# Split SiLU-multiply with four persistent tiles, in-place SiLU, split opening loads and a closing nop with manual dependencies

A Trainium2 kernel in Tile, reviewed for correctness before it was run.

## The reference

~~~python
import numpy as np
def setup_inputs():
    batch, seq, dim = (32, 512, 2048)
    return {'x': np.random.randn(batch, seq, dim).astype(np.float32)}
def reference(x: np.ndarray) -> np.ndarray:
    half_dim = x.shape[-1] // 2
    x1, x2 = (x[..., :half_dim].copy(), x[..., half_dim:].copy())
    silu_x1 = x1 * (1 / (1 + np.exp(-x1)))
    return (silu_x1 * x2).astype(np.float32)
import numpy as _np_drawn
_drawn = setup_inputs
def setup_inputs():
    _np_drawn.random.seed(145520721)
    return _drawn()
~~~

## The kernel before

This version passed the check below.

~~~python
from contextlib import ExitStack
import concourse.bass as bass
import concourse.tile as tile
from concourse import bass_utils, mybir
from concourse._compat import with_exitstack
def issue_ahead_of_the_first_barrier(nc):
    head, body = nc.main_func.blocks[:2]
    load = next(ins for ins in body.instructions if type(ins).__name__ == "InstDMACopy")
    at = next(
        j for j, ins in enumerate(head.instructions)
        if ins.engine == load.engine and type(ins).__name__ == "InstDrain"
    )
    body.instructions = [ins for ins in body.instructions if ins.name != load.name]
    head.instructions = head.instructions[:at] + [load] + head.instructions[at:]
@with_exitstack
def tile_split_silu_mul_kernel(
    ctx: ExitStack,
    tc: tile.TileContext,
    x: bass.AP,
    out: bass.AP,
):
    nc = tc.nc
    P = nc.NUM_PARTITIONS
    x_flat = x.flatten_outer_dims()
    out_flat = out.flatten_outer_dims()
    num_rows, in_cols = x_flat.shape
    half = in_cols // 2
    dt = x_flat.dtype
    K = 8
    KC_EDGE = 2
    KS = 4
    OPENING = [
        (slice(0, None, 4), slice(0, 2)),
        (slice(2, None, 4), slice(0, 4)),
        (slice(2, None, 4), slice(4, None)),
        (slice(0, None, 4), slice(2, None)),
        (slice(1, None, 2), slice(None)),
    ]
    PLAN = [K] * (num_rows // (P * K))
    in_pool = ctx.enter_context(tc.tile_pool(name="in_pool", bufs=2))
    out_pool = ctx.enter_context(tc.tile_pool(name="out_pool", bufs=2))
    plan = []
    row = 0
    for k in PLAN:
        plan.append((row, k))
        row += P * k
    assert row == num_rows
    n_tiles = len(plan)
    def view(flat, i):
        row0, k = plan[i]
        return flat[row0:row0 + P * k].rearrange("(p k) d -> p k d", k=k)
    nc.at_finalize(issue_ahead_of_the_first_barrier)
    ctx.enter_context(tc.manual_schedule())
    loaded = {}
    def load(i):
        xt = in_pool.tile([P, K, in_cols], dt, name="xt")
        nc.sync.dma_start(out=xt[:, :plan[i][1], :], in_=view(x_flat, i))
        loaded[i] = xt
    def silu(ot, xt, c, ce):
        nc.scalar.activation(
            out=ot[:, c:ce, :],
            in_=xt[:, c:ce, :half],
            func=mybir.ActivationFunctionType.Silu,
        )
    def mul(ot, xt, c, ce):
        nc.vector.tensor_mul(
            out=ot[:, c:ce, :],
            in0=ot[:, c:ce, :],
            in1=xt[:, c:ce, half:],
        )
    load(0)
    load(1)
    for i in range(n_tiles):
        xt = loaded.pop(i)
        ov = view(out_flat, i)
        ot = out_pool.tile([P, K, half], dt, name="ot")
        if i < n_tiles - 1:
            kc = KC_EDGE if i == 0 else K
            for c in range(0, K, kc):
                silu(ot, xt, c, c + kc)
                mul(ot, xt, c, c + kc)
            for ps, ks in OPENING if i == 0 else [(slice(None), slice(None))]:
                nc.scalar.dma_start(out=ov[ps, ks], in_=ot[ps, ks])
            if i + 2 < n_tiles:
                load(i + 2)
            continue
        for c in range(0, K, KS):
            silu(ot, xt, c, c + KS)
            mul(ot, xt, c, c + KS)
        for c in range(0, K, KS):
            nc.scalar.dma_start(out=ov[:, c:c + KS], in_=ot[:, c:c + KS])
_INS = ['x']
_OUTS = [((32, 512, 1024), 'float32')]
def kernel(**inputs):
    import numpy as _np
    import concourse.bacc as _bacc
    import concourse.tile as _tile
    from concourse import mybir as _mybir
    from concourse.bass_utils import run_bass_kernel_spmd as _run
    nc = _bacc.Bacc("TRN2", target_bir_lowering=False, num_devices=1)
    arrays, args = {}, []
    for name in _INS:
        a = _np.ascontiguousarray(inputs[name])
        if a.dtype.kind in "iu":
            a = a.astype(_np.int64)
        arrays[f"in_{name}_dram"] = a
        args.append(nc.dram_tensor(f"in_{name}_dram", a.shape, _mybir.dt.from_np(a.dtype), kind="ExternalInput").ap())
    for i, (shape, dtype) in enumerate(_OUTS):
        dt = _mybir.dt.from_np(_np.dtype(dtype))
        args.append(nc.dram_tensor(f"out_{i}_dram", shape, dt, kind="ExternalOutput").ap())
    with _tile.TileContext(nc) as tc:
        tile_split_silu_mul_kernel(tc, *args)
    r = _run(nc, [arrays], core_ids=[0])
    got = tuple(r.results[0][f"out_{i}_dram"] for i in range(len(_OUTS)))
    return got[0]
~~~

## The change

The kernel streams 16 blocks of 1024 rows through two fixed input tiles and two fixed output tiles, applying SiLU in place on the left half of the input and multiplying by the right half into the output tile. The hand move of the first load ahead of the barrier is dropped. Instead, the first two blocks are loaded in halves from the sync and scalar queues, the first block is computed in four pieces, and the last block is computed and stored in three. A `nop` on the sync engine takes dependencies on the late DMAs and the last multiply, so that most closing waits are met while the last store is still in flight.

~~~diff
--- before.py
+++ after.py
@@ -1,18 +1,13 @@
 from contextlib import ExitStack
 import concourse.bass as bass
 import concourse.tile as tile
-from concourse import bass_utils, mybir
+from concourse import mybir
 from concourse._compat import with_exitstack
-def issue_ahead_of_the_first_barrier(nc):
-    head, body = nc.main_func.blocks[:2]
-    load = next(ins for ins in body.instructions if type(ins).__name__ == "InstDMACopy")
-    at = next(
-        j for j, ins in enumerate(head.instructions)
-        if ins.engine == load.engine and type(ins).__name__ == "InstDrain"
-    )
-    body.instructions = [ins for ins in body.instructions if ins.name != load.name]
-    head.instructions = head.instructions[:at] + [load] + head.instructions[at:]
+K = 8
+FIRST = [(0, 2), (2, 4), (4, 6), (6, 8)]
+LAST = [(0, 2), (2, 5), (5, 8)]
+SYNC = mybir.DependencyInfo(mybir.DependencyClass.Sync, mybir.DependencyReason.DATA)
 @with_exitstack
 def tile_split_silu_mul_kernel(
     ctx: ExitStack,
     tc: tile.TileContext,
@@ -25,71 +20,57 @@
     out_flat = out.flatten_outer_dims()
     num_rows, in_cols = x_flat.shape
     half = in_cols // 2
     dt = x_flat.dtype
-    K = 8
-    KC_EDGE = 2
-    KS = 4
-    OPENING = [
-        (slice(0, None, 4), slice(0, 2)),
-        (slice(2, None, 4), slice(0, 4)),
-        (slice(2, None, 4), slice(4, None)),
-        (slice(0, None, 4), slice(2, None)),
-        (slice(1, None, 2), slice(None)),
-    ]
-    PLAN = [K] * (num_rows // (P * K))
-    in_pool = ctx.enter_context(tc.tile_pool(name="in_pool", bufs=2))
-    out_pool = ctx.enter_context(tc.tile_pool(name="out_pool", bufs=2))
-    plan = []
-    row = 0
-    for k in PLAN:
-        plan.append((row, k))
-        row += P * k
-    assert row == num_rows
-    n_tiles = len(plan)
-    def view(flat, i):
-        row0, k = plan[i]
-        return flat[row0:row0 + P * k].rearrange("(p k) d -> p k d", k=k)
-    nc.at_finalize(issue_ahead_of_the_first_barrier)
+    n_tiles = num_rows // (P * K)
+    assert n_tiles * P * K == num_rows
+    x_view = x_flat.rearrange("(n p k) d -> n p k d", p=P, k=K)
+    out_view = out_flat.rearrange("(n p k) d -> n p k d", p=P, k=K)
+    in_pool = ctx.enter_context(tc.tile_pool(name="in_pool", bufs=1))
+    out_pool = ctx.enter_context(tc.tile_pool(name="out_pool", bufs=1))
+    xts = [in_pool.tile([P, K, in_cols], dt, name=f"xt{j}") for j in range(2)]
+    ots = [out_pool.tile([P, K, half], dt, name=f"ot{j}") for j in range(2)]
     ctx.enter_context(tc.manual_schedule())
-    loaded = {}
+    dmas = []
     def load(i):
-        xt = in_pool.tile([P, K, in_cols], dt, name="xt")
-        nc.sync.dma_start(out=xt[:, :plan[i][1], :], in_=view(x_flat, i))
-        loaded[i] = xt
-    def silu(ot, xt, c, ce):
-        nc.scalar.activation(
-            out=ot[:, c:ce, :],
-            in_=xt[:, c:ce, :half],
-            func=mybir.ActivationFunctionType.Silu,
+        dmas.append(nc.sync.dma_start(out=xts[i % 2], in_=x_view[i]))
+    def load_rows(queue, i, a, b):
+        dmas.append(queue.dma_start(out=xts[i][:, a:b], in_=x_view[i][:, a:b]))
+    def silu(i, a, b):
+        x1 = xts[i % 2][:, a:b, :half]
+        nc.scalar.activation(out=x1, in_=x1, func=mybir.ActivationFunctionType.Silu)
+    def mul(i, a, b):
+        xt = xts[i % 2]
+        return nc.vector.tensor_mul(
+            out=ots[i % 2][:, a:b], in0=xt[:, a:b, :half], in1=xt[:, a:b, half:]
         )
-    def mul(ot, xt, c, ce):
-        nc.vector.tensor_mul(
-            out=ot[:, c:ce, :],
-            in0=ot[:, c:ce, :],
-            in1=xt[:, c:ce, half:],
-        )
-    load(0)
-    load(1)
-    for i in range(n_tiles):
-        xt = loaded.pop(i)
-        ov = view(out_flat, i)
-        ot = out_pool.tile([P, K, half], dt, name="ot")
-        if i < n_tiles - 1:
-            kc = KC_EDGE if i == 0 else K
-            for c in range(0, K, kc):
-                silu(ot, xt, c, c + kc)
-                mul(ot, xt, c, c + kc)
-            for ps, ks in OPENING if i == 0 else [(slice(None), slice(None))]:
-                nc.scalar.dma_start(out=ov[ps, ks], in_=ot[ps, ks])
-            if i + 2 < n_tiles:
-                load(i + 2)
+    def store(i, a, b):
+        dmas.append(nc.scalar.dma_start(out=out_view[i][:, a:b], in_=ots[i % 2][:, a:b]))
+    for i in range(2):
+        load_rows(nc.sync, i, 0, K // 2)
+        load_rows(nc.scalar, i, K // 2, K)
+    for i in range(n_tiles - 1):
+        if i == 0:
+            for a, b in FIRST:
+                silu(0, a, b)
+                mul(0, a, b)
+            store(0, 0, K)
+            load(2)
             continue
-        for c in range(0, K, KS):
-            silu(ot, xt, c, c + KS)
-            mul(ot, xt, c, c + KS)
-        for c in range(0, K, KS):
-            nc.scalar.dma_start(out=ov[:, c:c + KS], in_=ot[:, c:c + KS])
+        silu(i, 0, K)
+        mul(i, 0, K)
+        store(i, 0, K)
+        if i + 2 < n_tiles:
+            load(i + 2)
+    i = n_tiles - 1
+    for a, b in LAST:
+        silu(i, a, b)
+        last_mul = mul(i, a, b)
+    for a, b in LAST:
+        store(i, a, b)
+    seen = nc.sync.nop()
+    for ins in [*dmas[-12:-1], last_mul]:
+        tc.add_manual_dep(seen.ins, ins.ins.name, SYNC, reason="the closing waits")
 _INS = ['x']
 _OUTS = [((32, 512, 1024), 'float32')]
 def kernel(**inputs):
     import numpy as _np
~~~

## The check

The check is the build for the chip, then a run in the instruction-level simulator with its race detector on. The run must end, and the outputs must be finite and agree with the reference within bounds. The ways it can end:

A. it passes
B. a data race: two accesses to the same memory (SBUF, PSUM or DRAM) that nothing orders
C. a semaphore race: a wait that different increments can meet, or an increment or clear that is not ordered with a wait and can change what the wait sees
D. deadlock or hang: instructions wait on each other for ever, whether the build finds the cycle, the simulator stops, or the run times out
E. NaN or inf turns up in an output or on the way
F. wrong values: finite, but they differ from the reference by more than the check allows
G. a read of memory that was never written or still holds another tile's data, or an access out of bounds
H. the build refuses the kernel: no space, an operand or instruction that the hardware rules do not allow, or a check of the builder such as low-precision accumulation
I. the chip stops the program with an error

## The review, before the run

**Space and slots.** Each `xt` is 8 x 2048 x 4 = 64 KiB per partition and each `ot` is 32 KiB. Two of each make 192 KiB, the same as the old `bufs=2` pools, and the Trainium skill's page on SBUF leaves about 208 KiB usable. The doubtful part is `bufs=1` with both tiles made in a list comprehension. One shared slot would deadlock, because `xt0` is used again after `xt1` is first written. The names `f"xt{j}"` and `f"ot{j}"` differ, and a default tag follows the name, so each tile should have its own slot. No slot is ever requested a second time.

**Input tiles, reused while in flight.** `load(i + 2)` overwrites `xts[i % 2]`. Earlier accessors are the load of block i, the in-place `silu(i)` on ACT and `mul(i)` on DVE. All name the same tile object and precede the load in trace order, so the WAW and WAR edges are generated. For block 0 that means two loads, four activations and four multiplies. The last load is `load(15)` at i = 13, and i = 14 is excluded by `i + 2 < n_tiles`.

**In-place SiLU.** `out=x1, in_=x1` is an elementwise operation with identical patterns. `mul` reads `[:half]` after it by RAW across engines. The right half is never written by ACT. Pieces (0,2), (2,4), (4,6), (6,8) each fall inside one half-load, and `silu(1, 0, K)` overlaps both halves of block 1 and depends on both.

**Output tiles.** `mul(i)` writes `ots[i % 2]`, which `store(i - 2)` reads, giving a tracked WAR edge. `LAST` covers 0–2, 2–5, 5–8: all eight rows, each once. Stores cover blocks 0 to 15, each once.

**Engine order.** ACT issues two loads, four activations, store 0, silu 1, store 1 and so on. Store i waits for mul i, which waits for silu i (earlier on ACT) and store i-2 (earlier still). SP issues load i+2 after mul i. Every wait points backwards in trace order, so there is no cycle.

**DMA semaphores.** There are 36 DMAs: 4 opening loads, 14 store/load pairs (indices 4 to 31), store 14 (32), then three stores (33 to 35). If eight lanes are taken round robin, partners sit eight apart. Store i pairs with store i+4, and mul i+2 already waited for store i. From block 2 on, load i pairs with load i+4, which follows use of the earlier load; the opening loads (0 to 3) pair with 8 to 11, which also follow their use. At the tail, 33 pairs with load 12 (25), 34 with store 11 (26) and 35 with load 13 (27), all finished before. No two DMAs on one lane are in flight together.

**The closing nop.** This deserves the least trust, since it is the only hand-made dependency. `dmas[-12:-1]` is indices 24 to 34, all traced before the nop. `add_manual_dep(seen.ins, ins.ins.name, SYNC, ...)` makes the nop the dependent and the DMA its predecessor. The reverse reading would make stores wait on an instruction that waits for them. The documented helper adds an edge "to" the earlier instruction "from" the later one, which agrees with the order used here. The nop is the last SP instruction of the body, so nothing else is delayed. Up to nine waits can land on it, and the ordinary kernel tail also has to gather many. Store 35 is left to that tail.

**Build surface.** `DependencyClass.Sync`, `nc.sync.nop()` and an unsliced tile as `out=xts[i % 2]` are new here. All are plausible API, but the old code does not exercise them.

**Shapes and numerics.** `"(n p k) d -> n p k d"` gives the same row mapping on input and output as the old `view`, and 16 x 1024 = 16384 rows is asserted. All data is fp32, with the same Silu function as before. Both multiply inputs start at partition 0. PSUM is not used. Every byte is loaded before it is read.

**Removed hook.** Without `at_finalize`, the first load stays after the opening barrier, which is the safer place.

Chances: A 87%, B 1%, C 2%, D 4%, E 0.5%, F 0.5%, G 1%, H 3.5%, I 0.5%.

Forecast: A

## The result

The version passed the check. It also gave the right result on a Trainium2 chip.

## Why

No earlier try and no run with a part left out is shown, so this rests on the code, the passing check and the right result on the chip. The altered versions described below were not run.

**The input tiles.** `load(i + 2)` writes the same `xts[i % 2]` that `silu(i, ...)` rewrites in place and `mul(i, ...)` reads. The load is traced after both, so it waits for the multiply, which waits for the activation. With `load(i + 2)` placed above `mul(i, 0, K)`, the order would still be fixed, but the multiply would be ordered after the new block's data. That would give wrong values with no race to report.

**SiLU in place.** `x1` is both `out` and `in_` with one pattern, and the right half `[half:]` is never written by the activation. The multiply takes `[:half]` afterwards, an edge from ACT to DVE. An output slice shifted against the input would lose this safety.

**The output tiles.** `mul(i, ...)` writes `ots[i % 2]`, last read by the store of block i-2, and that store precedes it in trace order. The ranges in `LAST` are 0–2, 2–5 and 5–8, so all eight rows are written. A middle range of (2, 4) would leave row 4 of each partition uncomputed and unstored.

**Slots.** Both pools have `bufs=1`, and the two tiles stay apart because `f"xt{j}"` and `f"ot{j}"` differ. With one shared name, the first write of the second input tile would need the only slot. The first tile could not give it up until its later uses, including `load(2)`, which stands behind that write on the sync queue. The sizes fit: 2 x 64 KiB plus 2 x 32 KiB is 192 KiB per partition, as before.

**The closing nop.** There are 36 DMAs: 4 opening loads, 14 store and load pairs, the store of block 14, and three last stores. `dmas[-12:-1]` is therefore indices 24 to 34. It begins with the store of block 10, includes the loads of blocks 12 to 15, and stops short of the final store, index 35. With the nop as the waiting side, every edge points to something traced earlier, so no cycle arises.

With the two arguments reversed, or read the other way round, those four loads would wait for the nop. They stand ahead of it on the sync queue, so neither could proceed. The pass speaks against that reading. Nothing in the body waits for the nop, so it delays no data movement.

**What is not settled.** No output shows which waits the nop received or how the DMAs were spread over semaphores. A manual dependency with no effect could have passed too, since nothing in the body waits for the nop. It is also not shown whether the nop shortens the tail, or what dropping `issue_ahead_of_the_first_barrier` costs.

## On a chip

A simulator pass leaves open how DMA completions fall on the silicon, and the spread over semaphores is not printed here. The ScalarE page describes activations as piecewise approximations. The chip run gave the right result; nothing shown says how often it was repeated.

## The review in hindsight

The forecast was right. What decided it was following each tile through its next reuse: load after multiply on the inputs, multiply after store on the outputs, and then counting 36 DMAs to resolve `dmas[-12:-1]`.

One step was incomplete in its reasoning. The review says of the opposite reading of the arguments that "The reverse reading would make stores wait on an instruction that waits for them". In that reading the nop has no manual wait of its own. It would wait through queue order, which the review does not name: the loads of blocks 12 to 15 are in the slice and sit ahead of the nop on the sync engine, and the loads of blocks 14 and 15 come after multiplies that wait for the stores of blocks 10 and 11. This does not change the forecast.

The lane pairing rests on "If eight lanes are taken round robin", which the review marked as an assumption. No tool output confirms it, so that paragraph supports the forecast less than the tile-by-tile ordering does.

## What to carry to other kernels

When rotating pool tiles become fixed tiles indexed by parity, check that each tile has its own slot, and that each refill is traced after the last reader of the old data. Trace order decides which block a read sees, so a refill placed too early can be well ordered and still give wrong values. For a manual dependency, list the instructions the slice really contains, settle which side waits, and look for an instruction that is waited for but stands behind the waiting one on the same queue.
